# A change to a kernel

A Trainium2 kernel in raw Bass. Each change is traced through the code before it is run; then its result is given, and at the end why.

## The inputs

From the reference program:

~~~python
D_MODEL = 1024
BATCH = 1
SEQ = 1024
DEPTH = 2
GRID_W = 64
HEAD_DIM = 64
BLOCK = 128
A_HEADS = 8
A_KV = 2
B_HEADS = 8
B_KV = 2
WINDOW = 128
C_HEADS = 16
NA_ROWS = 8
NA_COLS = 16
MEM_LEN = 256
M_HEADS = 4
M_HEAD_DIM = 128
MEM_W = M_HEADS * M_HEAD_DIM
REL_BUCKETS = 32
REL_MAX_DIST = 128
ROPE_THETA = 10000.0
EPS = 1e-6
MIX_EVEN = A_HEADS * HEAD_DIM + B_HEADS * HEAD_DIM + MEM_W
MIX_ODD = C_HEADS * HEAD_DIM + MEM_W
SPLIT_EVEN = [A_HEADS * HEAD_DIM, A_KV * HEAD_DIM, A_KV * HEAD_DIM,
              B_HEADS * HEAD_DIM, B_KV * HEAD_DIM, B_KV * HEAD_DIM,
              MEM_W, MIX_EVEN]
SPLIT_ODD = [C_HEADS * HEAD_DIM, C_HEADS * HEAD_DIM, C_HEADS * HEAD_DIM,
             MEM_W, MIX_ODD]
IN_EVEN = sum(SPLIT_EVEN)
IN_ODD = sum(SPLIT_ODD)
N_EVEN = (DEPTH + 1) // 2
N_ODD = DEPTH // 2
DEPTH_2 = 1
N_MIXERS = 4
POOL_WINDOWS = (2, 4, 8, 16)
POOL_GROUP = D_MODEL // len(POOL_WINDOWS)
S5_GROUP = 16
S5_GROUPS = D_MODEL // S5_GROUP
S5_STATE = 64
def setup_inputs(seed=0):
    out = dict(first_inputs(seed))
    for name, value in second_inputs(seed + 1).items():
        if name != "x":
            out[name + "_2"] = value
    return out
def setup_inputs(seed=0):
    import zlib
    import numpy as np
    out = dict(_drawn_inputs(seed))
    spreads = {}
    factors = {'norm_gain': 5.195,
     'mem_norm_gain': 8.0,
     'q_norm_a': 8.0,
     'k_norm_a': 8.0,
     'sink_b': 8.0,
     'rel_bias': 3.097,
     'norm_mix_g_2': 4.008,
     'norm_ffn_g_2': 4.763,
     'pool_b_2': 6.988,
     'ffn_conv_b_2': 8.0}
    for name, (base, spread) in spreads.items():
        noise = np.random.default_rng([zlib.crc32(name.encode()), seed]).standard_normal(out[name].shape)
        drawn = base * np.exp(spread * noise) if base else spread * noise
        out[name] = __import__('jax').numpy.asarray(drawn.astype(out[name].dtype))
    for name, factor in factors.items():
        out[name] = (out[name] * factor).astype(out[name].dtype)
    return out
~~~

## The kernel

This version passes the check below. Parts that the changes do not touch are left out, as marked.

~~~python
import math
from contextlib import ExitStack
import numpy as np
import concourse.bass as bass
from concourse import mybir
F = mybir.dt.float32
R = mybir.dt.float32r
ALU = mybir.AluOpType
ACT = mybir.ActivationFunctionType
AX = mybir.AxisListType
S = 1024
DM = 1024
# ... lines 13 to 16 left out
HT_TILES = HID // 128
C_G0, C_G1, C_MEMG, C_FING, C_MIXG, C_FFNG, C_POOLB, C_POOLS = (8 * i for i in range(8))
C_CB = 64
C_CW = C_CB + 2 * HT_TILES
# ... lines 21 to 23 left out
B_S, B_PT, B_O, B_X = 2, 4, 6, 7
# ... lines 25 to 32 left out
HALF = (slice(0, 64), slice(64, 128))
class Signal:
    def __init__(self, sem):
        self.sem, self.n = sem, 0
# ... lines 37 to 42 left out
    def wait_ge(self, signal, value):
        if value > self.met.get(id(signal), 0):
            self.met[id(signal)] = value
            self.e.wait_ge(signal.sem, value)
class Half:
    def __init__(self, first, tiles, n, width, bank, last, rhs, kind, to):
        self.first, self.tiles, self.n, self.width, self.bank = first, tiles, n, width, bank
        self.last, self.rhs, self.kind, self.to = last, rhs, kind, to
        self.k0 = [sum(tiles[:j]) for j in range(len(tiles))]
        self.no = self.ea = self.ed = self.va = self.vd = self.vt = self.vp = 0
class Norm:
    def __init__(self, src, n, stat, base, bank, second=None):
        self.src, self.n, self.stat, self.base, self.bank, self.second = src, n, stat, base, bank, second
# ... lines 56 to 59 left out
        self.col = self.ring = self.dst = None
        self.before = []
class Chunk:
    def __init__(self, no, layer, i, kind, j, q_slot, kv_slot, keys, wants, slots, wide, bias, sink):
        self.no, self.layer, self.i, self.kind, self.j = no, layer, i, kind, j
        self.q_slot, self.kv_slot, self.keys, self.wants = q_slot, kv_slot, keys, wants
        self.n_slots, self.cols = slots
        self.wide, self.bias, self.sink = wide, bias, sink
        self.mem, self.grid = kind == "m", kind == "c"
        self.sg = 1 if self.grid and i % 2 == 0 else 0
# ... lines 70 to 73 left out
class Score:
    def __init__(self, c, pp, h, x, no):
        self.c, self.pp, self.h, self.x, self.t, self.no = c, pp, h, x, 2 * pp + x, no
        self.kt0, self.nk = c.keys(self.t)
        self.banks = [B_S, B_S + 1] if self.nk > 512 else [B_S + self.t % 2]
        self.cut = self.nk // 2 if self.nk > 512 else self.nk
        self.mx = self.rec = self.sink = self.turned = 0
        self.slot = 0
class Job:
    def __init__(self, c, pp, h, s0, s1):
        self.c, self.pp, self.h, self.scores = c, pp, h, (s0, s1)
        self.span = [range(c.keys(t)[0], c.keys(t)[0] + c.keys(t)[1] // 128) for t in (2 * pp, 2 * pp + 1)]
        both = [k for k in self.span[0] if k in self.span[1]]
        blocks = [(k, (0, 1)) for k in both]
        blocks += [(k, (0,)) for k in self.span[0] if k not in both] + [(k, (1,)) for k in self.span[1] if k not in both]
        self.banks, used = [[]], 0
        for k, who in blocks:
            if used + 128 * len(who) > 512:
                self.banks.append([])
                used = 0
            self.banks[-1].append((k, who, used))
            used += 128 * len(who)
        self.nos = []
def two_parts(ap, cut):
    return ap.rearrange("p (b n) -> p b n", n=cut)
class Fin:
    def __init__(self, c, pp, no, fin, yc, pv, rec):
        self.c, self.pp, self.no, self.fin, self.yc, self.pv, self.rec = c, pp, no, fin, yc, pv, rec
# ... lines 102 to 117 left out
        self.kind, self.at, self.group, self.unit, self.x = kind, at, group, unit, x
# ... lines 119 to 126 left out
        self.bank = (Y_BANKS[u][x], X_BANKS[x], Y_BANKS[u][x], Z_BANKS[x], Y_BANKS[u][x], Z_BANKS[x], Y_BANKS[u][x])[i]
# ... lines 128 to 132 left out
def build(nc, d):
    ctx = ExitStack()
    with ctx:
# ... lines 136 to 155 left out
        COL = sb("COL", [128, NCOL])
# ... lines 157 to 167 left out
        PS = ctx.enter_context(nc.psum_tensor("PS", [128, 8, 512], F))
# ... lines 169 to 177 left out
        FG = [X[:, 1, :], X[:, 2, :]]
# ... lines 179 to 186 left out
        HBUF = [PY[:, 1024:1536], PY[:, 1536:2048], SG[:, 0:512], SG[:, 512:1024]]
# ... lines 188 to 198 left out
        def moving(b, part, k):
            if b in (0, 1, 5):
                a = 512 if b == 5 else 0
                return HT[:, part, (0 if b == 0 else 4) + k, a:a + 512]
            o = 4096 * (2, 3, 4, 6).index(b) + 2048 * part + 512 * k
            return QKV[:, o:o + 512]
        def wplace(k, part):
            if k < 3:
                return WS[:, 2 * k:2 * k + 2, :, :].rearrange("p a b n -> p (a b n)")[:, 512 * part:512 * part + 512]
            if k < 5:
                return PT[:, k - 3, part, :]
            return HT[:, part, k - 5, 512:1024]
        def halves(ap, h):
            return ap[:, 512 * h:512 * h + 512]
        def by_tiles(ap):
            return ap.rearrange("p (q r c) -> p r q c", q=4, c=16)
        def of_rows(ap):
            return ap.rearrange("p (r q c) -> p r q c", q=4, c=16)
        def grid_columns(ap, q):
            return ap.rearrange("p (r q c) -> p r q c", q=4, c=16)[:, :, q, :]
        def q_at(slot, part, a=0, b=S):
            o = slot * 2048 + part * 1024
            return QKV[:, o + a:o + b]
        def k_at(slot, x, part, a=0, b=S):
            o = 4096 + slot * 6144 + 2048 * x + 1024 * part
            return QKV[:, o + a:o + b]
# ... lines 225 to 230 left out
        def y_at(c, part):
            if c < 8:
                return HT[:, part, c, :]
            o = 1024 * part + (0 if c == 8 else 4096 + 6144 + 2048 * (c - 9))
            return QKV[:, o:o + 1024]
        def mem_at(part, c):
            return QKV[:, 2048 * part + 256 * c:2048 * part + 256 * c + 256]
# ... lines 238 to 254 left out
        s_mm, s_ea, s_ed, s_flip, s_rs, s_rp = (signal(n) for n in ("s_mm", "s_ea", "s_ed", "s_flip", "s_rs", "s_rp"))
        s_score, s_mx, s_exp, s_sink, s_rec = (signal(n) for n in ("s_score", "s_mx", "s_exp", "s_sink", "s_rec"))
# ... lines 257 to 307 left out
        def ws(i, part, n):
            if ws_at[i] < NSPL:
                return WS[:, ws_at[i], part, 0:n]
            k = ws_at[i] - NSPL
            return PT[:, k // 2, k % 2, 256 * part:256 * part + n]
# ... lines 313 to 342 left out
                for i, (row, m) in enumerate(tiles[0]):
                    step = tiles[1][i][0] - row
                    out.append((RAW[slot][o:o + m, 0:128 * kn].rearrange("p (k n) -> p k n", n=128),
                                bass.AP(src.tensor, row * width + c0, [[width, m], [step * width, kn], [1, 128]])))
                    o += m
                return out
            return pieces, len(tiles), 128
        def products(h):
            for j in range(len(h.tiles)):
                if h.last:
                    ahead(h.first + j)
                elif j == 0:
                    ahead(h.first)
                if j == len(h.tiles) - 1:
                    h.no = s_mm.add()
                if h.last:
                    used[h.first + j] = (s_mm, h.no) if j == len(h.tiles) - 1 else (s_wused, s_wused.add())
                put("mm", h, j)
                if j < len(h.tiles) - 1:
                    yield
        OPS = {"hl": (1, 1), "q": (2, 2), "k": (4, 4), "kg": (4, 4), "qg": (2, 2), "v": (1, 0), "vg": (3, 0), "rope": (1, 0), "gate": (1, 1), "mv": (1, 1), "x": (0, 1)}
        tasks, done, deferred, late = [], {}, [], []
        ready, xt = {}, [(d_x[c], 16) for c in range(8)]
        fg_after, grid_v = [(d_keep, 48)] * 2, {}
        f1, rope_end = {"after": (s_flip, 0)}, [0, 0]
        gate_busy, held_by = {}, {}
        sg_free, yo_free = {}, []
        slot_free = {"Q0": (s_score, 0), "Q1": (s_score, 0), "Q3": (s_score, 0), "KV0": (s_pv, 0), "KV1": (s_pv, 0)}
        def leave(h):
            if h.kind == "gate":
                flush_late()
                gate_busy[h.to[0].sg, h.n] = True
# ... lines 375 to 380 stand in the diff
                at["f1"] = True
            h.ea, h.ed = s_ea.n, s_ed.n
            s_ea.add(a)
            s_ed.add(v)
            if h.kind in ("v", "rope"):
                h.f1 = f1["after"]
            if h.kind == "vg":
                h.f1 = fg_after[h.n]
            h.slot_free = slot_free.get(h.to[1]) if len(h.to) > 1 else None
            if h.kind == "x":
                h.x_back = xt[h.to[0]]
            if h.kind == "gate":
                h.sg = sg_free.get((h.to[0].sg, h.n))
            put("leave", h)
            if h.kind in ("hl", "q", "qg", "mv"):
                ready[h.to[0]] = [(s_ed, s_ed.n)]
            if h.kind == "gate":
                h.to[0].gate[h.n] = s_ed.n
            if h.kind == "x":
                xt[h.to[0]] = (s_ed, s_ed.n)
            h.end = (s_ea if h.kind in ("v", "vg", "rope") else s_ed, (s_ea if h.kind in ("v", "vg", "rope") else s_ed).n)
            if h.kind in ("k", "kg"):
                return other_head(h)
            if h.kind == "vg" and h.to[0] != "vc0":
                grid_v[h.to[0], h.n] = h
                return None
            if h.kind in ("v", "vg"):
                return flip_v(h)
            if h.kind == "rope":
                return rope(h)
            return None
        def other_head(h):
# ... lines 413 to 477 left out
        def step_deferred(turns=True):
            for g in list(deferred):
                if g[1]:
                    if not turns:
                        continue
# ... lines 483 to 519 left out
        def proj(name, us, kind, to, rhs, width=S, apart=False, only=None):
# ... lines 521 to 524 left out
                h = Half(first, tiles, n, w, at["bank"] % 2, n == nh - 1 or only is not None, rhs, kind, to)
# ... lines 526 to 549 left out
        def square(nm, c, need):
            flush_acc()
            for j in range(1 if nm.second is None else 2):
                if c == 0:
                    put("square", nm, c, j, need, None, (s_turn, s_turn.n), (s_sums, s_sums.n))
                    nm.acc[j] = (s_sq, s_sq.add())
                    continue
# ... lines 557 to 578 left out
        def norm_split(nm, col, dst, ring, before, need):
            nm.col, nm.dst, nm.ring, nm.before = col, dst, ring, before
# ... lines 581 to 597 left out
        def ht_half(n):
            return lambda part, c: HT[:, part, c, 512 * n:512 * n + 512]
# ... lines 600 to 603 left out
        def score(c, pp, h, x):
            s = Score(c, pp, h, x, s_score.add())
# ... lines 606 to 610 left out
            s_mx.add(1 if c.bias is None else 2)
            s.mx = s_mx.n
# ... lines 613 to 627 left out
        def turn_job(job, i):
# ... lines 629 to 632 left out
            if i == len(job.banks) - 1:
# ... lines 634 to 638 left out
        def finish(c, pp):
            for n in (0, 1) if c.grid else (pp // 2,):
# ... lines 641 to 648 left out
            if pp == 3 or not c.grid and pp == 1:
                ends = (0, 1) if c.grid else (pp // 2,)
# ... lines 651 to 664 left out
        def value_all(job, first, last):
            for i in range(first, last):
                values(job, i)
            if last < len(job.banks):
# ... lines 669 to 671 left out
            if job.pp == 3:
                slot_free[f"KV{job.c.kv_slot}"] = (s_pv, s_pv.n)
            return True
        def begin_job(job, news=()):
            old = pend["old"]
            pend["old"] = None
            nb = len(job.banks) if job else 0
            left = range(max(len(old.banks) - 2, 0), len(old.banks)) if old else ()
# ... lines 680 to 696 left out
        def go_on(job, news=()):
            for i in range(2, len(job.banks) if job else 0):
# ... lines 699 to 702 left out
            if job is None or len(job.banks) < 3:
# ... lines 704 to 717 left out
        def stream(c):
# ... lines 719 to 727 left out
            for pp in range(4):
                for h in range(c.nh):
# ... lines 730 to 741 left out
                    if c.grid:
# ... lines 743 to 745 left out
                    if c.grid:
                        for j, part, n in ((c.j, 1, 2 * pp + h - 1), (c.j + 1, 0, 2 * pp + h - 5)):
                            if n in (0, 1) and 0 < j < 8:
                                require(f"vc{j}")
                                flip_grid(grid_v[f"vc{j}", n], part)
            slot_free[f"Q{c.q_slot}"] = (s_score, s_score.n)
            if c.q_slot == 3:
                slot_free["KV0"] = (s_score, s_score.n)
            if c.kind == "b":
                mx_after[c.j % 2] = s_mx.n
# ... lines 756 to 774 left out
        def chunk_loop(layer, q_task, beside, rows, w_in, gate0, w_out, chunk_of, steps_of, env):
            last_rows = [rows(i) for i in range(12)]
            mine = [chunk_of(i) for i in range(12)]
            def gate_task(i, n):
                held_by[f"g{layer}{i}:{n}"] = (mine[i].sg, n)
                proj(f"g{layer}{i}:{n}", in_units(w_in, [(gate0 + c, m) for c, m in rows(i)]), "gate", (mine[i], None), ("h", layer), only=n)
# ... lines 781 to 913 left out
        def even_layer(env):
# ... lines 915 to 948 left out
            def rows(i):
# ... lines 950 to 962 left out
            return chunk_loop(0, q_task, beside, rows, w, 2048, d["w_out_even"], chunk_of, lambda i: 8 if i < 4 else 16, env)
        def odd_layer(env):
            w = d["w_in_odd"]
            kinds = [("m", j) for j in range(4)] + [("c", j) for j in range(8)]
            def q_task(i, only=None):
# ... lines 968 to 972 left out
                else:
                    proj(key, in_units(w, [(128 * j, 128)]), "qg", (key, f"Q{slot}", slot), ("h", 1))
# ... lines 975 to 990 left out
            def rows(i):
# ... lines 992 to 1000 left out
            return chunk_loop(1, q_task, beside, rows, w, 3584, d["w_out_odd"], chunk_of, lambda i: 8 if i < 4 else 16, env)
# ... lines 1002 to 1008 left out
        def table_read(j, pp, h):
            if pp != 1:
                v = (0, 1, 1, 2)[pp]
                table_end[table_at[j, v, h][0]] = s_mx.n
# ... lines 1013 to 1050 left out
        x_norm = [Norm(half_of(n), 512, SS, 512 * n, B_S + n) for n in (0, 1)]
        l1 = [Norm(half_of(n), 512, SS, 512 * n, B_S + n) for n in (0, 1)]
        fin = [Norm(half_of(n), 512, SS, 512 * n, B_S + n, C_FING) for n in (0, 1)]
        ffn = [Norm(half_of(n), 512, (SN, SM)[n], 512 * n, B_S + n) for n in (0, 1)]
# ... lines 1055 to 1081 left out
        def l1_first():
# ... lines 1083 to 1086 left out
            before = [(s_mx, s_mx.n), (s_ed, rope_end[1]), (s_flip, rope_end[0])] + eo_after
# ... lines 1088 to 1112 left out
        def mixed(n):
# ... lines 1114 to 1126 left out
            for c in range(8):
# ... lines 1128 to 1132 left out
                b.after = [xt[c], (s_mx, s_mx.n), (s_ylv, s_ylv.n)] + l1[1].lo[4:]
# ... lines 1134 to 1385 left out
        def sum_of(m, name, out, a, b, op, need):
            m.sums[name] = (s_gsv, s_gsv.add())
            cut = slice(0, 128 * m.n)
            put("weight sum", ROOM[m.raw[out]][:, cut], ROOM[m.raw[a]][:, cut], ROOM[m.raw[b]][:, cut], op, need)
# ... lines 1390 to 1457 left out
        def centre(m, c, to, col, need, at_, then):
            t, key = (VAL[m.x], to + str(m.x)) if to == "value" else (X[:, TG[m.x], :], TG[m.x])
            def go():
                mid = (s_ga, s_ga.add())
                put("centre", m, c, t, col, need + list(x_at.get(key, ())))
                soon(at_ + 1, lambda: taps(mid))
            def taps(mid):
                at1 = s_gd.add()
                done_ = (s_gd, s_gd.add())
                put("taps", m, c, t, col, at1, mid)
# ... lines 1468 to 1553 left out
        def fetch_hidden():
            while urooms and u_wanted:
# ... lines 1556 to 1558 left out
                if g == "x":
                    put("x part", b, i, r, list(after))
                    continue
# ... lines 1562 to 1606 left out
        env0.update(last=even_last, tail=even_tail)
        env1.update(before=l1_second(), last=odd_last, tail=odd_tail)
# ... lines 1609 to 1645 left out
        def tensor_program(e):
            w = Waits(e)
            until = {b: (s_mm, 0) for b in range(8)}
# ... lines 1649 to 1661 left out
            for kind, *of in steps:
                if kind == "mm":
# ... lines 1664 to 1666 left out
                    if j == 0:
                        w.wait_ge(*until[h.bank])
                    a = 512 * h.n
                    for k in range(h.tiles[j]):
                        c = h.rhs[1] * (h.rhs[0] == "y") + h.k0[j] + k
                        if h.rhs[0] == "memT":
# ... lines 1673 to 1677 left out
                            continue
# ... lines 1679 to 1684 left out
                        else:
                            w.wait_ge(*h.y[c])
                            rh, rl = y_at(c, 0)[:, a:a + 512], y_at(c, 1)[:, a:a + 512]
                        o = slice(128 * k, 128 * k + 128)
                        m = three(PS[:, h.bank, 0:h.width], wh[:, o], wl[:, o], rh, rl, j == 0 and k == 0, end and k == h.tiles[j] - 1)
                    if end:
                        m.then_inc(s_mm.sem, 1)
                        until[h.bank] = h.end
                    elif h.last:
                        m.then_inc(s_wused.sem, 1)
                elif kind == "flip v":
                    h, i, _, _, vd, _ = of
                    src = F1 if h.kind == "v" else FG[h.n]
                    w.wait_ge(s_ea, h.ea + OPS[h.kind][0])
                    w.wait_ge(*until[B_X])
                    for k in range(h.width // 128):
                        m = e.transpose(PS[:, B_X, 128 * k:128 * k + 128], src[:, 512 * i + 128 * k:512 * i + 128 * k + 128], ID[:, :])
                    m.then_inc(s_flip.sem, 1)
                    until[B_X] = (s_ed, vd)
                elif kind == "rope 1":
                    h, = of
                    w.wait_ge(s_ea, h.ea + 1)
                    w.wait_ge(*until[B_X])
                    flip(F1, B_X).then_inc(s_flip.sem, 1)
                    until[B_X] = (s_ea, h.va + 2)
                elif kind == "rope 4":
                    h, = of
                    w.wait_ge(s_ed, h.vd3)
                    w.wait_ge(*until[h.turned])
                    flip(RA, h.turned).then_inc(s_flip.sem, 1)
                    until[h.turned] = (s_ed, h.vd5)
                elif kind == "score":
                    s, = of
# ... lines 1718 to 1723 stand in the diff
                        out = PS[:, b, 0:s.cut]
                        if c.mem:
                            m0 = 256 * c.j
                            qh, ql = q_at(c.q_slot, 0)[:, qt], q_at(c.q_slot, 1)[:, qt]
                            kh, kl = k_at(c.kv_slot, 0, 0)[:, m0:m0 + 256], k_at(c.kv_slot, 0, 1)[:, m0:m0 + 256]
                            e.matmul(out, qh, kh, start=True, stop=False)
                            e.matmul(out, qh, kl, start=False, stop=False)
# ... lines 1731 to 1745 stand in the diff
                    m.then_inc(s_score.sem, 1)
                elif kind == "turn":
                    job, i = of
                    pb = (job.nos[i] - 1) % 2
                    w.wait_ge(s_exp, job.scores[1].no)
                    w.wait_ge(*until[B_PT + pb])
                    for k, who, o in job.banks[i]:
                        for z, x in enumerate(who):
                            p0 = 128 * (k - job.span[x][0])
                            m = e.transpose(PS[:, B_PT + pb, o + 128 * z:o + 128 * z + 128], p_at(job.c, job.scores[x].slot, p0, p0 + 128), ID[:, :])
                    m.then_inc(s_turn.sem, 1)
                    until[B_PT + pb] = (s_ptl, job.nos[i])
                elif kind == "values":
                    job, i = of
                    c, h, no = job.c, job.h, job.nos[i]
                    pb = (no - 1) % 2
                    first, final = i == 0, i == len(job.banks) - 1
                    for sig, value in ready[(c.wants[2], job.pp // 2) if c.grid else c.wants[2]]:
                        w.wait_ge(sig, value)
                    w.wait_ge(s_pth, no)
                    if first:
                        w.wait_ge(*until[B_O])
                    for part in (0, 1):
                        if part == 1:
                            w.wait_ge(s_ptl, no)
                        for z, (k, who, o) in enumerate(job.banks[i]):
                            n = 128 * len(who)
                            out = PS[:, B_O, 256 * h + 128 * who[0]:256 * h + 128 * who[0] + n]
                            p = PT[:, pb, part, o:o + n]
                            a, b = first and z == 0 and part == 0, final and z == len(job.banks[i]) - 1 and part == 1
                            if c.mem:
                                vv = (v_at(0) if c.layer == 0 else QKV[:, 6144:8192])[:, 512 * c.j + 256 * k:512 * c.j + 256 * k + 256]
                                m = e.matmul(out, vv[:, 0:128], p, start=a, stop=b)
                                if part == 0:
                                    e.matmul(out, vv[:, 128:256], p, start=False, stop=False)
                            else:
                                if c.grid:
                                    o = 512 * job.pp + 256 * (k % 2) + 128 * h
                                    vv = v_grid(k // 2)[:, o:o + 128]
                                else:
                                    vv = v_at(c.kv_slot)[:, 256 * k + 128 * h:256 * k + 128 * h + 128]
                                m = e.matmul(out, vv, p, start=a, stop=b)
                    m.then_inc(s_pv.sem, 1)
                elif kind == "finish":
                    f, = of
                    w.wait_ge(s_rec, f.rec)
                    w.wait_ge(*until[B_X])
# ... lines 1793 to 1796 left out
                    until[B_X] = (s_fin, f.fin + 1)
                    until[B_O] = (s_fin, f.y if f.c.mem else f.fin + 3)
                elif kind == "sums":
# ... lines 1800 to 1804 left out
                    w.wait_ge(*until[B_X])
# ... lines 1806 to 1810 left out
                    until[B_X] = (s_var, nm.var2 + 1 if both else nm.var)
                elif kind == "bcast":
# ... lines 1813 to 1818 left out
                    for b, o in [(nm.bank, 4)] + ([(nm.bank + 2, 12)] if both else []):
                        w.wait_ge(*until[b])
# ... lines 1821 to 1823 left out
                    until[nm.bank] = (s_nd, nm.nd[7]) if not both else (s_pd, blocks[nm.bank - B_S, 7].scaled)
                    if both:
                        until[nm.bank + 2] = until[nm.bank]
                elif kind == "bcast again":
                    nm, b, other = of
                    w.wait_ge(s_pow, nm.rstd)
                    w.wait_ge(*until[b])
# ... lines 1831 to 1833 left out
                    until[b] = until[other.bank] = (s_tv, nm.raws)
                elif kind == "pool mm":
# ... lines 1836 to 1839 left out
                    w.wait_ge(*until[bank])
# ... lines 1841 to 1843 left out
                    until[bank] = (s_px, px)
                elif kind == "ffn mm":
# ... lines 1846 to 1848 left out
                    if j == 0:
                        w.wait_ge(*until[p.bank])
# ... lines 1851 to 1856 left out
                    if end:
                        m.then_inc(s_fm.sem, 1)
                        until[p.bank] = (s_fd, p.freed)
                    else:
                        m.then_inc(s_wused.sem, 1)
                elif kind == "product":
# ... lines 1863 to 1866 left out
                    w.wait_ge(*until[p.bank])
# ... lines 1868 to 1876 left out
                    until[p.bank] = p.post
        def scalar_program(e):
            w = Waits(e)
            def act(out, in_, func=ACT.Copy, **more):
                return e.activation(out, in_, func, **more)
            def key_high(h, x):
                hi = k_at(h.to[2], x, 0, 512 * h.n, 512 * h.n + 512)
                scale = s8 if h.kind == "kg" else 1.0
                for y in (x, 1 - x):
                    act(hi[HALF[y], :], PS[HALF[x], h.bank, :], scale=scale).then_inc(s_ea.sem, 1)
            w.wait_ge(s_init, 1)
            act(YB[:, 0:1], ON[:, :], ACT.Square)
            for kind, *of in steps:
# ... lines 1890 to 1899 left out
                elif kind == "leave":
                    h, = of
                    if h.kind == "x":
                        continue
                    ps = PS[:, h.bank, 0:h.width]
                    a, b = 512 * h.n, 512 * h.n + 512
                    w.wait_ge(s_mm, h.no)
                    if h.kind == "vg":
                        w.wait_ge(*h.f1)
                        w.wait_ge(d_keep, 48)
                        grid, to = ps.rearrange("p (r c) -> p r c", c=64), FG[h.n].rearrange("p (w r c) -> p w r c", w=4, r=8)
                        act(to[:, 0:4:3], ps.rearrange("p (r w c) -> p w r c", w=2, c=32)).then_inc(s_ea.sem, 1)
                        act(to[:, 1], grid[:, :, 8:40]).then_inc(s_ea.sem, 1)
                        act(to[:, 2], grid[:, :, 24:56]).then_inc(s_ea.sem, 1)
                        continue
                    if h.kind in ("v", "rope"):
                        w.wait_ge(*h.f1)
                        act(F1[:, 0:h.width], ps).then_inc(s_ea.sem, 1)
                        continue
                    if h.kind == "gate":
                        if h.sg is not None:
                            w.wait_ge(*h.sg)
                        if h.to[0].sg:
                            w.wait_ge(d_keep, 48)
                        act(SGB[h.to[0].sg][:, a:b], ps, ACT.Tanh, scale=0.5).then_inc(s_ea.sem, 1)
                        continue
                    if h.slot_free is not None:
                        w.wait_ge(*h.slot_free)
                    slot = h.to[2]
                    if h.kind == "mv":
                        src, hi, _ = mem_v_parts(h)
                        act(hi, src).then_inc(s_ea.sem, 1)
                    elif h.kind == "hl" and h.rhs[0] == "mem":
                        m0 = 256 * h.to[4]
                        act(k_at(slot, 0, 0, m0, m0 + 256), ps, scale=1.0).then_inc(s_ea.sem, 1)
                    elif h.kind == "hl":
                        act(q_at(slot, 0, a, b), ps, scale=h.to[3]).then_inc(s_ea.sem, 1)
                    elif h.kind == "q":
                        for x in (0, 1):
# ... lines 1939 to 1945 stand in the diff
                    key_high(of[0], 1)
                elif kind == "flip v":
                    h, i, vt, _, _, free = of
                    w.wait_ge(s_flip, vt)
                    if free is not None:
                        w.wait_ge(*free)
                    src, hi, _ = v_parts(h, i)
                    act(hi, src, scale=1.0).then_inc(s_ea.sem, 1)
                elif kind == "rope 1":
                    h, = of
                    w.wait_ge(s_flip, h.vt)
                    act(RA, PS[:, B_X, :], ACT.Square).then_inc(s_ea.sem, 1)
                    act(F1[:, :], PS[:, B_X, :]).then_inc(s_ea.sem, 1)
                elif kind == "rope 4":
                    h, = of
                    a, b, slot = 512 * h.n, 512 * h.n + 512, h.to[2]
                    w.wait_ge(s_flip, h.vt2)
                    w.wait_ge(*h.slot_free)
                    if h.to[3] == "q":
                        for x in (0, 1):
                            act(q_at(slot, x, a, b)[HALF[x], :], PS[HALF[x], h.turned, :], scale=s8).then_inc(s_ea.sem, 1)
                    else:
                        for y in (0, 1):
                            act(k_at(slot, 0, 0, a, b)[HALF[y], :], PS[HALF[0], h.turned, :], scale=1.0).then_inc(s_ea.sem, 1)
                elif kind == "other keys":
                    h, = of
                    for y in (1, 0):
                        act(k_at(h.to[2], 1, 0, 512 * h.n, 512 * h.n + 512)[HALF[y], :], PS[HALF[1], h.turned, :], scale=1.0).then_inc(s_ea.sem, 1)
                elif kind == "exp":
                    s, = of
                    st = ST[:, (s.no - 1) % 8, :]
                    p = p_at(s.c, s.slot, 0, s.nk)
                    w.wait_ge(s_mx, s.mx)
                    if s.c.bias is None:
# ... lines 1980 to 1982 left out
                        src = PS[:, s.banks[0]:s.banks[0] + len(s.banks), 0:s.cut]
                        act(two_parts(p, s.cut), src, ACT.Exp, bias=st[:, 1:2], accum_out=st[:, 2:3]).then_inc(s_exp.sem, 1)
# ... lines 1985 to 1989 left out
                elif kind == "turn":
                    job, i = of
                    no, n = job.nos[i], sum(128 * len(b[1]) for b in job.banks[i])
# ... lines 1993 to 1995 left out
                    act(PT[:, pb, 0, 0:n], PS[:, B_PT + pb, 0:n], scale=1.0).then_inc(s_pth.sem, 1)
                elif kind == "finish":
                    f, = of
                    if not f.c.mem:
                        w.wait_ge(s_pv, f.pv)
                        w.wait_ge(s_fin, f.fin)
                        for x in (0, 1):
                            act(YB[HALF[x], :], PS[HALF[1 - x], B_O, 256 * x:256 * x + 256]).then_inc(s_yc.sem, 1)
                elif kind == "square":
                    nm, c, j, need, i, after, prev = of
                    scale = 1.0 if j == 0 else COL[:, nm.second + c:nm.second + c + 1]
# ... lines 2007 to 2009 left out
                    if c == 0:
                        w.wait_ge(*prev)
                        a = 1024 * j + nm.base
                        act(PY[:, a:a + nm.n], nm.src(c), ACT.Square, scale=scale).then_inc(s_sq.sem, 1)
                    else:
                        act(YS[:, i, 0:nm.n], nm.src(c), ACT.Square, scale=scale).then_inc(s_sq.sem, 1)
                elif kind == "nsplit":
                    nm, c = of
                    w.wait_ge(s_nd, nm.nd[c])
                    act(nm.dst(0, c), nm.ring[c % 4][:, 0:nm.n]).then_inc(s_nh.sem, 1)
# ... lines 2020 to 2040 left out
                elif kind == "half leave":
                    p, n = of
                    ps, T = PS[:, p.bank, :], HBUF[p.buf]
                    col = p.j + (HT_TILES if p.base else 0)
# ... lines 2045 to 2047 left out
                    if n == 0:
                        act(TAIL[:, p.at, :], ps[:, 510:512]).then_inc(s_fa.sem, 1)
                    act(T, ps, ACT.Identity, bias=COL[:, C_CB + col:C_CB + col + 1],
                        scale=COL[:, C_CW + 4 * HT_TILES + col:C_CW + 4 * HT_TILES + col + 1]).then_inc(s_fa.sem, 1)
                    if n == 1:
                        w0, w1 = COL[:, C_CW + col:C_CW + col + 1], COL[:, C_CW + 2 * HT_TILES + col:C_CW + 2 * HT_TILES + col + 1]
                        t0, t1 = TAIL[:, p.at, 0:1], TAIL[:, p.at, 1:2]
                        w.wait_ge(s_fa, p.left - 3)
                        act(T[:, 0:1], t1, ACT.Identity, bias=T[:, 0:1], scale=w1).then_inc(s_fa.sem, 1)
                        act(T[:, 1:2], t1, ACT.Identity, bias=T[:, 1:2], scale=w0).then_inc(s_fa.sem, 1)
                        w.wait_ge(s_fa, p.left - 2)
                        act(T[:, 0:1], t0, ACT.Identity, bias=T[:, 0:1], scale=w0).then_inc(s_fa.sem, 1)
# ... lines 2060 to 2072 left out
                        w.wait_ge(*i())
                    act(wplace(p.place, 0), p.src).then_inc(s_gh.sem, 1)
                elif kind == "post":
                    p, = of
                    if p.by is not s_ga:
                        continue
                    w.wait_ge(s_gm, p.no + 1)
                    for sig, value in p.after:
                        w.wait_ge(sig, value)
                    act(p.out, PS[:, p.bank, :]).then_inc(s_ga.sem, 1)
                elif kind == "centre":
                    m, c, t, col, need = of
                    for sig, value in need:
                        w.wait_ge(sig, value)
                    act(t, X[:, c, :], ACT.Identity, bias=COL[:, C_CB + col:C_CB + col + 1],
                        scale=COL[:, C_CW + 4 * HT_TILES + col:C_CW + 4 * HT_TILES + col + 1]).then_inc(s_ga.sem, 1)
                elif kind == "silu":
                    t, need = of
                    w.wait_ge(*need)
                    act(X[:, t, :], X[:, t, :], ACT.Silu).then_inc(s_ga.sem, 1)
                elif kind == "u split":
                    src, landed, b, k, no, _, _ = of
                    w.wait_ge(*landed)
                    w.wait_ge(s_gm, no)
                    act(moving(b, 0, k), src).then_inc(s_uh.sem, 1)
        def vector_program(e):
            w = Waits(e)
            def take(out, src, hi, scale=1.0):
                if scale == 1.0:
                    return e.tensor_tensor(out, src, f32(hi), ALU.subtract)
                return e.scalar_tensor_tensor(out=out, in0=src, scalar=scale, in1=f32(hi), op0=ALU.mult, op1=ALU.subtract)
            def put_q(ps, slot, a, b, ea):
                for x in (0, 1):
# ... lines 2106 to 2116 stand in the diff
                for y in (x, 1 - x):
                    take(lo[HALF[y], :], ps[HALF[x], :], hi[HALF[x], :], s8 if h.kind == "kg" else 1.0).then_inc(s_ed.sem, 1)
            e.memset(ON[:, :], 1.0).then_inc(s_init.sem, 1)
            e.memset(MH[:, :], -0.5).then_inc(s_init.sem, 1)
            for kind, *of in steps:
                if kind == "split":
                    i, = of
                    if half_lo[i][0] is not s_wlov:
                        continue
                    u, o, n = subs[i]
                    w.wait_ge(s_whi, i + 1)
                    w.wait_ge(d_raw[raw_slot(u)], raw_at[u])
                    e.tensor_tensor(ws(i, 1, n), RAW[raw_slot(u)][:, o:o + n], f32(ws(i, 0, n)), ALU.subtract).then_inc(s_wlov.sem, 1)
                elif kind == "leave":
                    h, = of
                    ps = PS[:, h.bank, 0:h.width]
                    a, b = 512 * h.n, 512 * h.n + 512
                    if h.kind in ("v", "vg", "rope"):
                        continue
                    slot = h.to[2] if len(h.to) > 2 else None
                    if h.kind == "x":
                        xs = X[:, h.to[0], a:b]
                        w.wait_ge(s_mm, h.no)
                        w.wait_ge(*h.x_back)
                        e.tensor_tensor(xs, xs, ps, ALU.add).then_inc(s_ed.sem, 1)
                    elif h.kind == "gate":
                        sl = SGB[h.to[0].sg][:, a:b]
                        w.wait_ge(s_ea, h.ea + 1)
                        e.scalar_tensor_tensor(out=sl, in0=sl, scalar=1.0, in1=ps, op0=ALU.add, op1=ALU.mult).then_inc(s_ed.sem, 1)
                    elif h.kind == "mv":
                        src, hi, lo = mem_v_parts(h)
                        w.wait_ge(s_ea, h.ea + 1)
                        take(lo, src, hi).then_inc(s_ed.sem, 1)
                    elif h.kind == "hl" and h.rhs[0] == "mem":
                        m0 = 256 * h.to[4]
                        w.wait_ge(s_ea, h.ea + 1)
                        take(k_at(slot, 0, 1, m0, m0 + 256), ps, k_at(slot, 0, 0, m0, m0 + 256)).then_inc(s_ed.sem, 1)
                    elif h.kind == "hl":
                        w.wait_ge(s_ea, h.ea + 1)
                        take(q_at(slot, 1, a, b), ps, q_at(slot, 0, a, b), h.to[3]).then_inc(s_ed.sem, 1)
# ... lines 2157 to 2163 stand in the diff
                    h, = of
                    key_low(h, PS[:, h.bank, :], 1, h.va + 2)
                elif kind == "flip v":
                    h, i, _, va, _, _ = of
                    src, hi, lo = v_parts(h, i)
                    w.wait_ge(s_ea, va)
                    take(lo, src, hi).then_inc(s_ed.sem, 1)
                elif kind == "rope 1":
                    h, = of
                    w.wait_ge(s_ea, h.va + 1)
                    e.tensor_reduce(SS[:, 0:8], RA.rearrange("p (g f) -> p g f", f=64), AX.X, ALU.add).then_inc(s_ed.sem, 1)
                    w.wait_ge(s_ed, h.vd + 1)
                    e.tensor_scalar(SS[:, 0:8], SS[:, 0:8], 1.0 / 64, EPS, ALU.mult, ALU.add).then_inc(s_ed.sem, 1)
                elif kind == "rope 3":
                    h, = of
                    a3 = RA.rearrange("p (g f) -> p g f", f=64)
                    w.wait_ge(s_rs, h.vp)
                    w.wait_ge(s_rp, h.vp2 + 7)
                    e.tensor_tensor(a3, a3, SS[:, 8:16].unsqueeze(2).to_broadcast([128, 8, 64]), ALU.mult).then_inc(s_ed.sem, 1)
                elif kind == "rope 4":
                    h, = of
                    if h.to[3] == "q":
                        put_q(PS[:, h.turned, :], h.to[2], 512 * h.n, 512 * h.n + 512, h.va4)
                    else:
                        key_low(h, PS[:, h.turned, :], 0, h.va4 + 2)
                elif kind == "other keys":
                    h, = of
                    key_low(h, PS[:, h.turned, :], 1, h.va5 + 2)
                elif kind == "score":
                    s, = of
                    c = s.c
                    st = ST[:, (s.no - 1) % 8, :]
                    p = p_at(c, s.slot, 0, s.nk)
                    src = PS[:, s.banks[0]:s.banks[0] + len(s.banks), 0:s.cut]
                    w.wait_ge(s_score, s.no)
                    if c.bias is None:
                        e.tensor_reduce(st[:, 1:2], src, AX.XY, ALU.max, negate=True).then_inc(s_mx.sem, 1)
                        continue
# ... lines 2202 to 2212 left out
                    e.tensor_tensor_reduce(out=two_parts(p, s.cut), in0=src, in1=two_parts(bias, s.cut), scale=1.0, scalar=NEG,
                                           op0=ALU.add, op1=ALU.max, accum_out=st[:, 0:1]).then_inc(s_mx.sem, 1)
                    w.wait_ge(s_mx, s.mx - 1)
                    if c.sink is not None:
                        k = c.sink[s.h]
                        e.tensor_scalar(st[:, 1:2], st[:, 0:1], SK[:, k:k + 1], -1.0, ALU.max, ALU.mult).then_inc(s_mx.sem, 1)
                    else:
                        e.tensor_scalar(st[:, 1:2], st[:, 0:1], -1.0, None, ALU.mult).then_inc(s_mx.sem, 1)
# ... lines 2221 to 2236 left out
                elif kind == "turn":
                    job, i = of
                    no, n = job.nos[i], sum(128 * len(b[1]) for b in job.banks[i])
                    pb = (no - 1) % 2
                    w.wait_ge(s_pth, no)
                    take(PT[:, pb, 1, 0:n], PS[:, B_PT + pb, 0:n], PT[:, pb, 0, 0:n]).then_inc(s_ptl.sem, 1)
                elif kind == "finish":
# ... lines 2244 to 2246 left out
                    if c.grid:
# ... lines 2248 to 2256 left out
                    w.wait_ge(s_ed, max(c.gate) if c.grid else c.gate[f.pp // 2])
                    e.scalar_tensor_tensor(out=sg, in0=spread, scalar=0.5, in1=sg, op0=ALU.mult, op1=ALU.mult).then_inc(s_fin.sem, 1)
                    if c.mem:
# ... lines 2260 to 2262 left out
                        continue
                    w.wait_ge(s_yc, f.yc + 2)
                    for x in (0, 1):
                        e.tensor_tensor(YB[HALF[x], :], YB[HALF[x], :], PS[HALF[x], B_O, 256 * x:256 * x + 256], ALU.add).then_inc(s_fin.sem, 1)
# ... lines 2267 to 2295 left out
                elif kind == "nscale":
                    nm, c, need = of
                    T = nm.ring[c % 4][:, 0:nm.n]
# ... lines 2299 to 2306 left out
                    e.scalar_tensor_tensor(out=T, in0=nm.src(c), scalar=COL[:, nm.col + c:nm.col + c + 1], in1=PS[:, nm.bank, 0:nm.n],
                                           op0=ALU.mult, op1=ALU.mult).then_inc(s_nd.sem, 1)
                elif kind == "nsplit lo":
                    nm, c = of
                    w.wait_ge(s_nh, nm.nh[c])
                    e.tensor_tensor(nm.dst(1, c), nm.ring[c % 4][:, 0:nm.n], f32(nm.dst(0, c)), ALU.subtract).then_inc(s_nlv.sem, 1)
# ... lines 2313 to 2327 left out
                elif kind == "block sum":
# ... lines 2329 to 2337 left out
                    e.scalar_tensor_tensor(out=H[:, 16:PW], in0=X[:, c, sl], scalar=GFM[:, c:c + 1], in1=PS[:, B_S + n + 2, :],
# ... lines 2339 to 2352 left out
                elif kind == "block diff":
# ... lines 2354 to 2362 left out
                    e.scalar_tensor_tensor(out=X[:, c, sl], in0=X[:, c, sl], scalar=COL[:, C_FING + c:C_FING + c + 1],
                                           in1=PS[:, B_S + n, :], op0=ALU.mult, op1=ALU.mult).then_inc(s_pd.sem, 1)
# ... lines 2365 to 2379 left out
                elif kind == "half conv":
                    p, n = of
                    ps, T = PS[:, p.bank, :], HBUF[p.buf]
                    col = C_CW + p.j + (HT_TILES if p.base else 0)
                    w0, w1 = COL[:, col:col + 1], COL[:, col + 2 * HT_TILES:col + 2 * HT_TILES + 1]
                    w.wait_ge(s_fa, p.left)
                    e.scalar_tensor_tensor(out=T[:, 1:512], in0=ps[:, 0:511], scalar=w1, in1=T[:, 1:512], op0=ALU.mult, op1=ALU.add).then_inc(s_fd.sem, 1)
                    w.wait_ge(s_fd, p.freed - 1)
                    e.scalar_tensor_tensor(out=T[:, 2:512], in0=ps[:, 0:510], scalar=w0, in1=T[:, 2:512], op0=ALU.mult, op1=ALU.add).then_inc(s_fd.sem, 1)
# ... lines 2389 to 2422 left out
                elif kind == "post":
                    p, = of
                    if p.by is not s_gd:
                        continue
# ... lines 2427 to 2430 left out
                elif kind == "taps":
                    m, c, t, col, at1, centre = of
                    w0, w1 = COL[:, C_CW + col:C_CW + col + 1], COL[:, C_CW + 2 * HT_TILES + col:C_CW + 2 * HT_TILES + col + 1]
# ... lines 2434 to 2458 left out
        def gpsimd_program(e):
# ... lines 2460 to 2463 left out
            for kind, *of in steps:
                if kind == "split":
                    i, = of
                    if half_lo[i][0] is not s_wlop:
                        continue
# ... lines 2469 to 2511 left out
        def sync_program(e):
# ... lines 2513 to 2520 left out
            for kind, *of in steps:
# ... lines 2522 to 2524 left out
                elif kind == "load":
# ... lines 2526 to 2533 left out
                    for dst, src in units[u](slot):
                        e.dma_start(dst, src).then_inc(d_raw[slot].sem, 16)
# ... lines 2536 to 2548 left out
                elif kind == "window load":
                    j, mx, turned, flips, ropes = of
                    w.wait_ge(s_flip, flips)
                    w.wait_ge(s_ed, ropes)
                    w.wait_ge(s_mx, mx)
                    w.wait_ge(s_turn, turned)
                    e.dma_start(bias_at(j), d["band"][j, :, :, :]).then_inc(d_bias.sem, 16)
                elif kind == "store":
                    c, n, y = of
                    w.wait_ge(s_fin, y)
                    e.dma_start(d["yd"][c.i, :, 512 * n:512 * n + 512], YG[:, 512 * n:512 * n + 512] if c.grid else YO).then_inc(d_y[n].sem, 16)
# ... lines 2560 to 2569 left out
                elif kind == "table load":
                    j, v, h, i, mx = of
                    for sig, value in l1[1].lo[4:]:
                        w.wait_ge(sig, value)
                    w.wait_ge(s_mx, mx)
                    e.dma_start(BT[i], d["grid"][2 * j + h, v, :, :]).then_inc(d_bt[i].sem, 16)
# ... lines 2576 to 2590 left out
                elif kind == "x part":
# ... lines 2592 to 2607 left out
                elif kind == "weight load":
# ... lines 2609 to 2615 left out
                    else:
                        f = m.at + (which in (A21, A22))
                        rows = d["ffn_out"][128 * m.g0:128 * (m.g0 + 2 * m.n), 128 * f:128 * f + 128]
                        src = rows.rearrange("(k z p) n -> z p k n", z=2, p=128)[1 if which in (A12, A22) else 0]
# ... lines 2620 to 2674 left out
def kernel(**inputs):
# ... lines 2676 to 2683 left out
    arrays = dict(
        xT=a["x"][0].T, memT=a["mem"][0].T, cols=cols, qn=a["q_norm_a"][0], kn=a["k_norm_a"][0],
        sink=a["sink_b"][0], band=band_tables(a["rel_bias"]), grid=grid_tables(a["rpb_c"][0]),
# ... lines 2687 to 2704 left out
~~~

## The check

Each version is built for the chip and then run in the instruction-level simulator with its race detector on. The run must end, and the outputs must be finite and agree with the reference within bounds. A version can fail by a data race, a semaphore race, a deadlock, NaN or inf, wrong values, a read of memory that it has not written, or a refusal by the build. The simulator fills memory that was never written with NaN and refuses most reads of bytes that still belong to an earlier tile. The race detector takes semaphore waits and drains, with what follows from them, as order. Queue order serves between TensorE's matmuls and transposes, except in the row-tile case below; on another engine it does not order a compute instruction's write after an earlier compute instruction's read, whatever the distance. It also counts as data races, when nothing orders them, two engines on one PSUM bank and 32-partition quadrant, reads included; two matmuls from different row tiles of one tiling mode into one bank and quadrant; and two Pool instructions in which different Q7 cores both read or both write the same 16 partitions, the cores being counted from each operand's start partition. A wait on an engine's compute instruction covers its earlier compute instructions. Most reads of SBUF or PSUM bytes last written under another tensor's name are refused, padding included.

## Change 1, to the kernel above

~~~diff
--- before.py
+++ after.py
@@ -375,6 +375,8 @@
             a, v = OPS[h.kind]
             if h.kind in ("k", "kg"):
                 a, v = a // 2, v // 2
+            if h.kind == "qg" and h.n == 1:
+                a = 4
             if h.kind in ("v", "rope"):
                 while at["f1"]:
                     step_deferred()
@@ -1718,6 +1720,23 @@
                     c, h = s.c, s.h
                     for sig, value in ready[c.wants[0]] + ready[c.wants[1]]:
                         w.wait_ge(sig, value)
+                    if c.grid:
+                        bank = s.banks[0]
+                        w.wait_ge(*until[bank])
+                        col = (0, 8, 24, 32)[s.pp]
+                        kh, kl = [], []
+                        for x in (0, 1):
+                            for part, to in ((0, kh), (1, kl)):
+                                to.append(k_at(c.kv_slot, h, part).rearrange("p (r c) -> p r c", c=64)[:, 4 * x:4 * x + 12, col:col + 32])
+                        q = [q_at(c.q_slot, h)[:, 512 * x + 128 * s.pp:512 * x + 128 * s.pp + 128] for x in (0, 1)]
+                        out = [PS[:, B_S + x, 0:384].rearrange("p (r c) -> p r c", c=32) for x in (0, 1)]
+                        e.matmul(out[s.x], q[s.x], kh[s.x], start=True, stop=False)
+                        until[bank] = (s_mx, s.mx)
+                        if s.x == 1:
+                            for x in (0, 1):
+                                rows = HALF[h ^ x]
+                                e.matmul(out[x], q[x][rows], kl[x][rows], start=False, stop=True).then_inc(s_score.sem, 1)
+                        continue
                     qt = slice(128 * s.t, 128 * s.t + 128)
                     for i, b in enumerate(s.banks):
                         w.wait_ge(*until[b])
@@ -1731,15 +1750,8 @@
                             m = e.matmul(out, ql, kh, start=False, stop=True)
                         else:
                             a = 128 * s.kt0 + i * s.cut
-                            if c.grid:
-                                q = q_at(c.q_slot, h)[:, 512 * s.x + 128 * s.pp:512 * s.x + 128 * s.pp + 128]
-                                col = (0, 8, 24, 32)[s.pp]
-                                kh, kl = (k_at(c.kv_slot, h, part).rearrange("p (r c) -> p r c", c=64)[:, 4 * s.x:4 * s.x + 12, col:col + 32]
-                                          for part in (0, 1))
-                                out = out.rearrange("p (r c) -> p r c", c=32)
-                            else:
-                                q = q_at(c.q_slot, h)[:, qt]
-                                kh, kl = (k_at(c.kv_slot, h, part, a, a + s.cut) for part in (0, 1))
+                            q = q_at(c.q_slot, h)[:, qt]
+                            kh, kl = (k_at(c.kv_slot, h, part, a, a + s.cut) for part in (0, 1))
                             e.matmul(out, q, kh, start=True, stop=False)
                             m = e.matmul(out, q, kl, start=False, stop=True)
                         until[b] = (s_exp, s.no) if c.bias is None else (s_mx, s.mx)
@@ -1939,7 +1951,8 @@
                             act(q_at(slot, x, a, b)[HALF[x], :], ps[HALF[x], :], scale=s8).then_inc(s_ea.sem, 1)
                     elif h.kind == "qg":
                         for x in (0, 1):
-                            act(by_tiles(q_at(slot, x, a, b))[HALF[x]], of_rows(ps)[HALF[x]], scale=1.0).then_inc(s_ea.sem, 1)
+                            for y in (0, 1)[:h.n + 1]:
+                                act(by_tiles(q_at(slot, x, a, b))[HALF[x ^ y]], of_rows(ps)[HALF[x]], scale=1.0).then_inc(s_ea.sem, 1)
                     else:
                         key_high(h, 0)
                 elif kind == "other head":
@@ -2106,11 +2119,11 @@
                     dst = q_at(slot, x, a, b)
                     w.wait_ge(s_ea, ea + x + 1)
                     take(dst[HALF[1 - x], :], ps[HALF[x], :], dst[HALF[x], :], s8).then_inc(s_ed.sem, 1)
-            def put_grid_q(ps, slot, a, b, ea):
+            def put_grid_q(ps, slot, a, b, ea, n):
                 for x in (0, 1):
                     dst = by_tiles(q_at(slot, x, a, b))
-                    w.wait_ge(s_ea, ea + x + 1)
-                    take(dst[HALF[1 - x]], of_rows(ps)[HALF[x]], dst[HALF[x]]).then_inc(s_ed.sem, 1)
+                    w.wait_ge(s_ea, ea + (n + 1) * (x + 1))
+                    take(dst[HALF[1 - x ^ n]], of_rows(ps)[HALF[x]], dst[HALF[x]]).then_inc(s_ed.sem, 1)
             def key_low(h, ps, x, ea):
                 hi, lo = (k_at(h.to[2], x, part, 512 * h.n, 512 * h.n + 512) for part in (0, 1))
                 w.wait_ge(s_ea, ea)
@@ -2157,7 +2170,7 @@
                     elif h.kind == "q":
                         put_q(ps, slot, a, b, h.ea)
                     elif h.kind == "qg":
-                        put_grid_q(ps, slot, a, b, h.ea)
+                        put_grid_q(ps, slot, a, b, h.ea, h.n)
                     else:
                         key_low(h, ps, 0, h.ea + 2)
                 elif kind == "other head":
~~~

### Trace

1. The hunks in order.
 - `leave`: a "qg" half with `h.n == 1` adds 4 to `s_ea` instead of 2.
 - PE "score": a grid branch with its own `until` wait. It issues the high-key matmul per score and issues both low-key matmuls at `s.x == 1`, on 64 partitions each, with two `s_score` increments. It touches banks `B_S`, `B_S + 1` (2, 3).
 - The old grid arm inside the general loop goes.
 - ACT "qg": the second half (n=1) writes each high part to both partition halves.
 - `put_grid_q`: takes `n`; the wait target and destination half change. Its caller passes `h.n`.

2. Counting of `s_ea` for n=1. ACT runs `for x in (0, 1)` and `for y in (0, 1)[:h.n + 1]`: the slice has length 2 for n=1, so there are 4 increments. For n=0 the slice is `(0,)`, so there are 2. The plan adds `a = 4` or `OPS["qg"][0]` = 2. `h.ea = s_ea.n` is taken before `s_ea.add(a)`. Counts agree, and later halves' bases shift with the plan.

3. DVE waits. `w.wait_ge(s_ea, ea + (n + 1) * (x + 1))` gives ea+1, ea+2 for n=0 and ea+2, ea+4 for n=1. ACT order for n=1 is (x0,y0), (x0,y1), (x1,y0), (x1,y1), so ea+2 means both copies of head 0 stand and ea+4 both of head 1. DVE's overwrite therefore follows both ACT writes.

4. Which half receives the low part? `1 - x ^ n` parses as `(1 - x) ^ n`. For n=0, x=0,1 gives halves 1,0, as before. For n=1 it gives 0,1, that is x itself. Thus for n=1 the low part replaces the high part in `HALF[x]`, and the second copy stays in `HALF[1 - x]`. The subtraction reads `dst[HALF[x]]` and writes the same elements in the same order; there is no shifted overlap. It has one SBUF and one PSUM tensor input, which the Trainium skill allows for VectorE. No two SBUF inputs arise with differing quadrants.

5. PSUM sharing during this evacuation. With n=1, DVE at x=0 reads `ps[HALF[0]]` after ea+2 while ACT may read `ps[HALF[1]]` for x=1. These are different quadrants. At x=1, DVE waits ea+4, when ACT has finished. No collision. The destinations are also apart: `q_at(slot, 0)` against `q_at(slot, 1)`. `until[h.bank] = h.end` is an `s_ed` value whose last DVE instruction waited ea+4, so the bank's release covers all ACT reads. The slot-free wait still precedes ACT's first write, and DVE follows ACT.

6. Arithmetic. `k_at(slot, h, part)` holds the head's key in both halves: `key_high` and `key_low` loop `y in (x, 1 - x)`. The full 128-row high matmul gives (q high + q low)·k high, whichever half holds which. The low matmul now takes only one half, so it must be the q-high half. `rows = HALF[h ^ x]`.
 - h=0: x=0 half 0, x=1 half 1.
 - h=1: x=0 half 1, x=1 half 0.
 From step 4, query columns 0..511 (n=0) have high in `HALF[h]`, and columns 512..1023 (n=1) in `HALF[1 - h]`. The score x reads `512 * x + 128 * s.pp`, so x equals n: all four agree. Lost is q low·k low, a product of two rounding remainders, second-order small.

7. Operands. `q[x][rows]` is 64 by 128, `kl[x][rows]` 64 by 12 by 32, output 128 by 384 fp32 = 1536 bytes, within one 2 KiB bank. Both inputs start at partition 0 or 64, legal row tile positions. The highest column is 32+32=64 and the last row 16, inside the 1024 columns. The names are the tensors written before, and the `ready` lists are waited before either matmul.

8. Accumulation. At pp=0, h=0: x=0 waits `until[2]`, starts bank 2 with `start=True`, and records `(s_mx, s.mx)`. At x=1 bank 3 is waited and started, then bank 2 gets its low term from rows 0–63 and bank 3 from rows 64–127. `s.banks[0]` is `B_S + s.t % 2`, and t=2pp+x, so bank and x match at pp=3 as well. The two concurrent row tiles use different banks, so the different-row-tile rule is not met. Within one bank the pair is a 128-row matmul followed by a 64-row one: different tiling modes with common rows, and queue order serves. The reader cannot release bank 2 earlier, because its `s_score` increment now comes after the second matmul. `start` on bank 3 clears only bank 3's bits.

9. Can the wait for the first of the two `s_score` increments be met by the second? DVE waits `s.no` for x=0, and the two increments come from different row tiles. If the second finished first, bank 2 would be read early. The Trainium skill, on TensorE, states that packed MATMULs on different row groups still start and end in program order. The check says a wait on an engine's compute instruction covers its earlier compute instructions, though queue order is excepted across row tiles. On the first two statements the count n belongs to bank 2 and n+1 to bank 3. Some risk remains in how the detector applies the exception to increments.

10. Late release of x=0: can it deadlock? DVE's "score" x=0 now waits for PE to reach score x=1. A PE step between the pair that needs DVE work placed after score x=0 would block. For a grid job the key tiles are four with two shared, if `c.keys` gives three tiles each shifted by one: 2·256 fills bank one, and the two singles the second. So a job has two turns. A "turn" needs `s_exp` of an earlier job and an `s_ptl` two turns back; old "values" need turns already placed. These would not block if the new scores sit among them. A "values" for a turn placed after score x=0 would block, since it needs DVE's `s_ptl`. The placing lines of `begin_job`, `go_on` and `stream` are left out, so this cannot be settled.

11. Other users of the counts. `until[bank]` before was `(s_mx, s.mx)` for biased chunks; `table_read` takes `s_mx.n`, consistent with grid chunks having a bias. `slot_free` for Q uses `s_score.n` after the chunk, met by the last low matmul, with all earlier reads covered. Total increments per pair stay 2. The general loop without the grid arm still serves the banded chunks with the same `a` and `s.cut`.

12. Weighing: layout, counts, banks and evacuation close by the printed lines. The riskiest new access is DVE's read of bank 2 after the first of two increments from different row tiles. It closes on program-order completion of matmuls and the order of `e.matmul(out[x], ...)`. Second is an unseen step between the two scores, a possible deadlock. Neither is shown by a printed line, so a pass is forecast, with a semaphore race and a deadlock as the alternatives.

Verdict before the run: it passes the check (chance of passing: 64 in 100).

### Result

The version passed the check. It also gave the right result on a Trainium2 chip.

## Why change 1 passed

A near version failed with a data race:

~~~text
PsumBankConflict: PSUM bank conflict (core 0): DVE READ(PS) and the earlier Activation READ(PS) both use PSUM bank 1, partitions 0-31, and nothing orders them: the earlier instruction is Activation instruction #1211 and engine DVE is only synchronized with Activation instructions through #1209.
Prior Instruction I-5470 : ACT Activation out=[dt.float32r@QKV_set+1049088:[[16384, 64], [16, 8], [128, 4], [1, 16]]] in=[dt.float32@PS_set+512:[[4096, 64], [1, 512]], 0, 1, 0] func=ActivationFunctionType.Copy  update:S[s_ea]++1
[cut]
~~~

From that version to this one:

~~~diff
--- before.py
+++ after.py
@@ -1951,6 +1951,6 @@
                             act(q_at(slot, x, a, b)[HALF[x], :], ps[HALF[x], :], scale=s8).then_inc(s_ea.sem, 1)
                     elif h.kind == "qg":
-                        for y in (0, 1)[:h.n + 1]:
-                            for x in (0, 1):
+                        for x in (0, 1):
+                            for y in (0, 1)[:h.n + 1]:
                                 act(by_tiles(q_at(slot, x, a, b))[HALF[x ^ y]], of_rows(ps)[HALF[x]], scale=1.0).then_inc(s_ea.sem, 1)
                     else:
@@ -2123,5 +2123,5 @@
                 for x in (0, 1):
                     dst = by_tiles(q_at(slot, x, a, b))
-                    w.wait_ge(s_ea, ea + 4 if n == 1 and x == 1 else ea + x + 1)
+                    w.wait_ge(s_ea, ea + (n + 1) * (x + 1))
                     take(dst[HALF[1 - x ^ n]], of_rows(ps)[HALF[x]], dst[HALF[x]]).then_inc(s_ed.sem, 1)
             def key_low(h, ps, x, ea):
~~~

The easiest place to break is PSUM during the evacuation of the second "qg" half. With `h.n == 1`, ACT reads each partition half of the bank twice, so DVE must not read a half until both ACT reads of it are done.

This version holds because `for x in (0, 1)` is the outer loop and DVE waits `ea + (n + 1) * (x + 1)`. ea+2 covers both ACT reads of `ps[HALF[0]]`, and ea+4 covers both of `ps[HALF[1]]`. What may overlap at x=0 is DVE on one half and ACT on the other, in different quadrants.

In the near version `y` was outer: halves 0, 1, 0, 1. DVE's first wait was `ea + x + 1`, that is ea+1, which left the third ACT read of `HALF[0]` unordered.

The message fits: DVE is synchronized through #1209, the first copy, and the conflicting read is #1211, two later. Its input is bank 1 from partition 0. Its output offset 1049088 is 64·16384 + 512: partition 64, column 512, the second copy of x=0. The message names partitions 0-31 as the conflict; the printed input covers 64 partitions, all of `HALF[0]`.

The rule is the check's, and the Trainium skill's PSUM page agrees: two engines on one bank and quadrant collide, reads included. Before the change ACT read each half once, so ea+x+1 was enough.

The trace in hindsight. Steps 3 and 5 decided it: they order the four ACT copies, put DVE behind ea+2 and ea+4, and set the remaining overlap in different quadrants, which is the hazard the near version hit. Step 12 ranked DVE's read of bank 2 as the riskiest access, while the near run shows the evacuation bank was the place that broke.

Step 9's doubt about the two increments from different row tiles, and step 10's about a step placed between the paired scores, were left open. Step 10 rested on left-out placing lines, and its key-tile count on an assumed `c.keys`. The passing simulator run settles both for the check; the correct chip run is separate evidence.

To carry over. When an evacuation gains a second ACT read of the same PSUM partitions, list the ACT instructions in loop order and check that the DVE wait covers the last ACT read of each bank and quadrant DVE reads, not only the write it needs.
